# A change to a kernel

A Trainium2 kernel in Tile. Each change is traced through the code before it is run; then its result is given, and at the end why.

## The inputs

From the reference program:

~~~python
D_MODEL = 1024
BATCH = 1
SEQ = 512
DEPTH = 1
CHUNK = 64
HGRN_WIDTH = D_MODEL // 2
CONV_WIDTH = D_MODEL - HGRN_WIDTH
HGRN_EXPAND = 128
HGRN_HEADS = HGRN_WIDTH // HGRN_EXPAND
HGRN_HEAD_V = HGRN_WIDTH // HGRN_HEADS
CONV_KERNEL = 31
IN_COLS = 4 * HGRN_WIDTH + 2 * CONV_WIDTH
N_EXPERTS = 16
N_EXPERT_GROUPS = 4
EXPERTS_PER_GROUP = N_EXPERTS // N_EXPERT_GROUPS
TOP_K = 2
D_EXPERT = D_MODEL // 2
ALPHA = (2 * DEPTH) ** 0.25
BETA = (8 * DEPTH) ** -0.25
EPS = 1e-5
kernel_name = "hybrid_hgrn2_conformer_conv_grouped_moe_deepnorm"
_first_inputs = setup_inputs
_narrow_inputs = setup_inputs
~~~

The reference program's inputs, by name, type and shape:

~~~text
x: float32 [1, 512, 1024]
c: float32 [1, 1024]
ada_w: float32 [1, 1024, 6144]
ada_b: float32 [1, 6144]
w_in: float32 [1, 1024, 3072]
b_in: float32 [1, 3072]
hgrn_lb: float32 [1, 512]
hgrn_norm_w: float32 [1, 128]
conv_w: float32 [1, 31, 512]
conv_b: float32 [1, 512]
conv_ln_g: float32 [1, 512]
conv_ln_b: float32 [1, 512]
w_out: float32 [1, 1024, 1024]
b_out: float32 [1, 1024]
ln1_g: float32 [1, 1024]
ln1_b: float32 [1, 1024]
router_w: float32 [1024, 16]
router_bias: float32 [16]
w_gate: float32 [1, 16, 1024, 512]
w_up: float32 [1, 16, 1024, 512]
w_down: float32 [1, 16, 512, 1024]
ln2_g: float32 [1, 1024]
ln2_b: float32 [1, 1024]
~~~

## The kernel

This version passes the check below. Parts that the changes do not touch are left out, as marked.

~~~python
import math
from contextlib import ExitStack
from types import SimpleNamespace
import concourse.bass as bass
import concourse.tile as tile
from concourse import mybir
F32 = mybir.dt.float32
F32R = mybir.dt.float32r
F16 = mybir.dt.float16
BF16 = mybir.dt.bfloat16
I32 = mybir.dt.int32
AF = mybir.ActivationFunctionType
OP = mybir.AluOpType
AX = mybir.AxisListType
ET = mybir.EngineType
PSUM = bass.MemoryType.PSUM
# ... lines 17 to 20 left out
ALPHA = 2.0 ** 0.25
EPS = 1e-5
def bcast_rows(ap, n, parts=128):
    return bass.AP(tensor=ap.tensor, offset=ap.offset, ap=[[0, parts], [1, n]])
def router(nc, tc, K, work, psum, lg_ps):
    v, g, s = nc.vector, nc.gpsimd, nc.scalar
    sg = work.tile([128, 4, 16], F32, name="sg")
    for t in range(4):
        s.activation(sg[:, t, :], lg_ps[t], AF.Sigmoid)
    sb = work.tile([128, 4, 4, 4], F32, name="sb")
    sb16 = sb.rearrange("p t g e -> p t (g e)")
    v.tensor_tensor(sb16, sg, K.rbias[:, None, :].to_broadcast([128, 4, 16]), op=OP.add)
# ... lines 33 to 36 left out
    for d in (1, 2, 3):
        n = 4 - d
        v.tensor_tensor(cmp[:, :, :n], sbm[:, :, d:], sbm[:, :, :n], op=OP.is_gt)
        v.tensor_tensor(rank[:, :, :n], rank[:, :, :n], cmp[:, :, :n], op=OP.add)
        v.tensor_tensor(rank[:, :, d:], rank[:, :, d:], cmp[:, :, :n], op=OP.subtract)
# ... lines 42 to 46 left out
    v.tensor_reduce(gs.rearrange("p t g -> p (t g)"), tmp, axis=AX.X, op=OP.add)
    gm = work.tile([128, 4], F32, name="gm")
    v.tensor_reduce(gm, gs, axis=AX.X, op=OP.max)
    eq = work.tile([128, 4, 4], F32, name="eq")
    v.tensor_tensor(eq, gs, gm[:, :, None].to_broadcast([128, 4, 4]), op=OP.is_equal)
    v.tensor_tensor(eq, eq, K.gcode[:, None, :].to_broadcast([128, 4, 4]), op=OP.mult)
    v.tensor_reduce(gm, eq, axis=AX.X, op=OP.max)
    v.tensor_tensor(eq, eq, gm[:, :, None].to_broadcast([128, 4, 4]), op=OP.is_equal)
    v.tensor_tensor(sel, sel, eq.rearrange("p t g -> p (t g)")[:, :, None].to_broadcast([128, 16, 4]), op=OP.mult)
# ... lines 56 to 62 left out
    v.tensor_tensor(code, sel3, K.eidx[:, None, :].to_broadcast([128, 4, 16]), op=OP.mult)
    hi = work.tile([128, 4], F32, name="hi")
    v.tensor_reduce(hi, code, axis=AX.X, op=OP.max)
    sel1 = work.tile([128, 4, 16], F32, name="sel1")
    v.tensor_tensor(sel1, code, hi[:, :, None].to_broadcast([128, 4, 16]), op=OP.is_equal)
# ... lines 68 to 70 left out
    v.tensor_reduce(ws[:, 0, :], wv, axis=AX.X, op=OP.add)
    v.tensor_tensor(wv, sel1, sg, op=OP.mult)
    v.tensor_reduce(ws[:, 1, :], wv, axis=AX.X, op=OP.add)
# ... lines 74 to 76 left out
    v.tensor_tensor(ws[:, 0, :], ws[:, 0, :], ws[:, 1, :], op=OP.subtract)
# ... lines 78 to 86 left out
    v.tensor_tensor(K.cnt, cnt, K.ebase, op=OP.subtract)
    pos = work.tile([128, 4, 16], F32, name="pos")
    v.tensor_tensor(pos, car, pc[:, 0, :].rearrange("p (t e) -> p t e", t=4), op=OP.add)
    slot = work.tile([128, 2, 4], F32, name="slot")
    ps_ = work.tile([128, 4, 16], F32, name="ps_")
    v.tensor_tensor(ps_, sel3, pos, op=OP.mult)
    v.tensor_reduce(slot[:, 0, :], ps_, axis=AX.X, op=OP.add)
    v.tensor_tensor(ps_, sel1, pos, op=OP.mult)
    v.tensor_reduce(slot[:, 1, :], ps_, axis=AX.X, op=OP.add)
    v.tensor_tensor(slot[:, 0, :], slot[:, 0, :], slot[:, 1, :], op=OP.subtract)
    v.tensor_copy(K.slot, slot)
    for n, iot, dst, nc_ in ((32, K.iota32, K.dst32, 256), (64, K.iota64, K.dst64, 128)):
        parts = 128 // n
        loi = work.tile([128, 2, 4], I32, name="loi", bufs=2)
        lo = work.tile([128, 2, 4], F32, name="lo", bufs=2)
        col = work.tile([128, 2, 4], F32, name="col", bufs=2)
        v.tensor_scalar(loi, K.slot, n - 1, None, op0=OP.bitwise_and)
        v.tensor_copy(lo, loi)
        v.tensor_tensor(col, slot, lo, op=OP.subtract)
        pi = psum.tile([128, nc_], F32, name="pi")
        i = 0
        for k in range(2):
            for t in range(4):
                oh = work.tile([128, 128], F16, name="oh", bufs=3)
                v.tensor_scalar(oh, iot, lo[:, k, t:t + 1], None, op0=OP.is_equal)
                rh = work.tile([128, nc_], F16, name=f"rh{n}", bufs=3)
                v.tensor_scalar(rh, K.iotac[:, 0:256:n // 32], col[:, k, t:t + 1], K.tokc[:, k, t:t + 1],
                                op0=OP.is_equal, op1=OP.mult)
                nc.tensor.matmul(pi, oh, rh, start=i == 0, stop=i == 7)
                i += 1
        tc_ = parts / 4.0
        pad = work.tile([128, nc_], F32, name=f"pad{n}")
        v.tensor_scalar(pad, pi, 0.0, K.pad32 if n == 32 else K.pad64, op0=OP.is_equal, op1=OP.mult)
        if n == 32:
            v.scalar_tensor_tensor(dst, pi, K.qm4, pad, op0=OP.add, op1=OP.add)
            v.tensor_scalar(K.idx, dst, 2047, None, op0=OP.bitwise_and)
        else:
            half = work.tile([128, nc_], F32, name="half")
            v.tensor_scalar(half, pi, 0.5, K.hm2, op0=OP.mult, op1=OP.add)
            v.tensor_tensor(dst, half, pad, op=OP.add)
def moe_consts(nc, K, C, W):
    v, g = nc.vector, nc.gpsimd
    io = W.tile([128, 256], I32, name="io")
    g.iota(io[:, :128], pattern=[[1, 128]], base=0, channel_multiplier=-1)
    K.ident = C.tile([128, 128], F32, name="ident")
    v.tensor_scalar(K.ident, io[:, :128], 0.0, None, op0=OP.is_equal)
    K.tri = C.tile([128, 128], BF16, name="tri")
    v.tensor_scalar(K.tri, io[:, :128], 0.0, None, op0=OP.is_gt)
    K.onesb = C.tile([128, 128], BF16, name="onesb")
# ... lines 136 to 151 stand in the diff
    K.tokc = C.tile([128, 2, 4], F32, name="tokc")
    v.tensor_copy(K.tokc, io4)
    io5 = W.tile([128, 1], I32, name="io5")
    g.iota(io5, pattern=[[0, 1]], base=0, channel_multiplier=1)
    K.qm4 = C.tile([128, 1], F32, name="qm4")
    K.hm2 = C.tile([128, 1], F32, name="hm2")
    K.pad32 = C.tile([128, 1], F32, name="pad32")
    K.pad64 = C.tile([128, 1], F32, name="pad64")
    for q in range(4):
        v.memset(K.qm4[32 * q:32 * q + 32], float(q - 4))
        v.memset(K.hm2[32 * q:32 * q + 32], float(q // 2 - 2))
    v.tensor_copy(K.pad32, io5)
    v.tensor_copy(K.pad64, io5)
    v.tensor_scalar(K.pad32, K.pad32, K.qm4, 4096.0, op0=OP.subtract, op1=OP.add)
    v.tensor_scalar(K.pad64, K.pad64, K.hm2, 2048.0, op0=OP.subtract, op1=OP.add)
    K.gcode = C.tile([128, 4], F32, name="gcode")
    K.rank0 = C.tile([128, 16, 4], F32, name="rank0")
    K.eidx = C.tile([128, 16], F32, name="eidx")
    K.ebase = C.tile([128, 16], F32, name="ebase")
# ... lines 171 to 176 left out
    K.rbias = C.tile([128, 16], F32, name="rbias")
    K.wk = C.tile([128, 2, 4], F32, name="wk")
    K.slot = C.tile([128, 2, 4], I32, name="slot_i")
    K.cnt = C.tile([128, 16], I32, name="cnt_i")
    K.rexp = C.tile([128, 4], F32, name="rexp")
    v.memset(K.rexp, -0.5)
def moe_tables(K, C):
    K.idx = C.tile([128, 256], I32, name="idx_i")
    K.dst32 = C.tile([128, 256], I32, name="dst32")
    K.dst64 = C.tile([128, 128], I32, name="dst64")
    K.g2q = C.tile([128, 256], F32, name="g2q")
    K.g2h = C.tile([128, 512], F32, name="g2h")
def moe_loads(nc, K, wp, w_gate, w_up, w_down):
    def load(e):
        gu, dn = [], []
        for k in range(8):
# ... lines 193 to 195 left out
            gu.append(w)
        for f in range(4):
            w = wp.tile([128, 1024], F32, name="wt")
            nc.sync.dma_start(w, w_down[e, f * 128:(f + 1) * 128, :])
            dn.append(w)
        return gu, dn
    return load
def moe(nc, tc, K, work, psum, wload, wpre, u2d, ysd):
    v, g, s, pe = nc.vector, nc.gpsimd, nc.scalar, nc.tensor
    u2q = u2d.rearrange("t (q c) -> (t q) c", q=4)
    W = dict(wpre)
    XE = [work.tile([128, 256], F32, name=f"xe{i}", bufs=1) for i in range(4)]
    HB = [work.tile([128, 256], F32, name=f"hb{i}", bufs=1) for i in range(4)]
    def gather(e, b):
        xg = work.tile([128, 256], F32, name="xg", bufs=6) if b < 2 else XE[b % 4]
        c = e * 16 + b
        g.indirect_dma_start(out=xg, out_offset=None, in_=u2q,
                             in_offset=bass.IndirectOffsetOnAxis(ap=K.idx[:, c:c + 1], axis=0))
        return xg
    def gu(e, b, xgs, hb):
# ... lines 216 to 219 left out
        pt = psum.tile([128, 2, 4, m], F32, name="pt", bufs=2)
        for i, xg in enumerate(xgs):
            for c in range(2):
                pe.transpose(pt[:, c, :, 32 * i:32 * i + 32], xg[:, c * 128:(c + 1) * 128], K.ident)
        xT = work.tile([128, 2, 4, m], F32, name="xT", bufs=2)
        v.tensor_copy(xT, pt)
        pg = psum.tile([128, 2, cw], F32, name="pg", bufs=2)
        wgu = W[e][0]
# ... lines 228 to 232 left out
        sl = work.tile([128, cw], F32, name="sl", bufs=2)
        s.activation(sl, pg[:, 0, :], AF.Silu)
        h = HB[hb][:, :cw]
        v.tensor_tensor(h, pg[:, 1, :], sl, op=OP.mult)
        return e, b, n, hb
    def dn(e, b, n, hb):
# ... lines 239 to 242 left out
        ph = psum.tile([128, n, 128], F32, name="ph", bufs=2)
        for c in range(n):
            pe.transpose(ph[:, c, :], h[:, c * 128:(c + 1) * 128], K.ident)
        hT = work.tile([128, n, 128], F32, name="hT", bufs=2)
        v.tensor_copy(hT, ph)
        dw = 1024 // nt
        po = psum.tile([128, dw], F32, name="po", bufs=2)
        wd = W[e][1]
        for f in range(4):
            j, c = divmod(f, n)
            for q in range(nt):
                pe.matmul(po[m * q:m * q + m, :], hT[:, c, j * m:j * m + m], wd[f][:, dw * q:dw * q + dw],
                          start=f == 0, stop=f == 3)
        o = work.tile([128, dw], F32, name="o", bufs=2)
        v.tensor_tensor(o, po, K.g2q if n == 1 else K.g2h, op=OP.mult)
        dst, c = (K.dst32, e * 16 + b) if n == 1 else (K.dst64, e * 8 + b // 2)
        g.indirect_dma_start(out=ysd.rearrange("r (q c) -> (r q) c", c=dw),
                             out_offset=bass.IndirectOffsetOnAxis(ap=dst[:, c:c + 1], axis=0), in_=o, in_offset=None)
    engines = (ET.PE, ET.Activation, ET.DVE, ET.Pool)
    def extras(e, first, second):
        n_e = nc.values_load(K.cnt[0:1, e:e + 1], engines=engines, min_val=0, max_val=512)
        def level(b, prev, xgs):
            hb = next(i for i in (0, 1) if i != prev[3])
# ... lines 266 to 287 left out
    for e in range(NE):
        if e + 2 < NE:
            if e + 2 not in W:
                W[e + 2] = wload(e + 2)
# ... lines 292 to 295 left out
def layer_stats(nc, K, work, z, n, tag):
    v = nc.vector
    st = work.tile([128, n // 512, 6], F32, name=tag + "st", bufs=2)
    for i in range(n // 512):
        v.bn_stats(st[:, i, :], z[:, i * 512:(i + 1) * 512])
    mv = work.tile([128, 3], F32, name=tag + "mv", bufs=2)
    v.bn_aggr(mv[:, 0:2], st.rearrange("p a b -> p (a b)"))
    v.tensor_scalar(mv[:, 1:2], mv[:, 1:2], EPS, None, op0=OP.add)
    nc.gpsimd.tensor_tensor(mv[:, 2:3], mv[:, 1:2], K.rexp[:, 0:1], op=OP.pow)
    return mv[:, 0:1], mv[:, 2:3]
def tail(nc, tc, K, work, ysd, out):
    v, g = nc.vector, nc.gpsimd
    rows = []
    for k in range(2):
        for t in range(4):
            r = work.tile([128, 1024], F32, name=f"r{k}", bufs=2)
            nc.sync.dma_start(r, ysd[k * 512 + t * 128:k * 512 + (t + 1) * 128, :])
            rows.append(r)
    for t in range(4):
        z = K.x1a[:, t, :]
        v.scalar_tensor_tensor(z, rows[t], K.wk[:, 0, t:t + 1], z, op0=OP.mult, op1=OP.add)
    for t in range(4):
        z = K.x1a[:, t, :]
        v.scalar_tensor_tensor(z, rows[4 + t], K.wk[:, 1, t:t + 1], z, op0=OP.mult, op1=OP.add)
        mean, rstd = layer_stats(nc, K, work, z, 1024, "f")
        y = work.tile([128, 1024], F32, name="yo", bufs=2)
        v.scalar_tensor_tensor(y, z, mean, K.ln2g, op0=OP.subtract, op1=OP.mult)
        v.scalar_tensor_tensor(y, y, rstd, K.ln2b, op0=OP.mult, op1=OP.add)
        nc.sync.dma_start(out[t * 128:(t + 1) * 128, :], y)
NCH = 8
# ... lines 326 to 334 stand in the diff
    rows = W.tile([128, 128], F32, name="rows")
    v.memset(rows, 0.0)
    names = [("b_in", 24), ("conv_b", 4), ("conv_ln_g", 4), ("conv_ln_b", 4), ("c", 8)]
    r = 0
    K.c0 = {}
    for nm, n in names:
        nc.gpsimd.dma_start(rows[r:r + n, :], I[nm].rearrange("o (r c) -> (o r) c", c=128))
        K.c0[nm] = r
        r += n
    pt = psum.tile([128, 512], F32, name="ms", bufs=4)
    nc.tensor.transpose(pt[:, :128], rows, K.ident)
    K.cols = C.tile([128, 64], F32, name="cols")
    v.tensor_copy(K.cols, pt[:, :64])
    cw = W.tile([31, 512], F32, name="cw")
    nc.gpsimd.dma_start(cw, I["conv_w"][0])
    pw = psum.tile([128, 512], F32, name="ms", bufs=4)
    for m in range(4):
        nc.tensor.transpose(pw[:, m * 31:(m + 1) * 31], cw[:, m * 128:(m + 1) * 128], K.ident[:31, :31])
    K.convw = C.tile([128, 4, 31], F32, name="convw")
    v.tensor_copy(K.convw.rearrange("p m j -> p (m j)"), pw[:, :124])
    K.nbf = C.tile([128, 4], F32, name="nbf")
    v.tensor_scalar(K.nbf, K.cols[:, 4:8], -1.0, None, op0=OP.mult)
def col(K, nm, i):
    c = K.c0[nm] + i
    return K.cols[:, c:c + 1]
def mixer(nc, tc, K, I, psum, A, modd, spill, u2d):
    v, g, s, pe = nc.vector, nc.gpsimd, nc.scalar, nc.tensor
    def ms():
        return psum.tile([128, 512], F32, name="ms", bufs=4)
    def pj():
        return psum.tile([128, 512], F32, name="pj", bufs=4)
    def t2():
        return A.tile([128, 512], F32, name="t2", bufs=T2)
    def q4():
        return A.tile([128, 1024], F32, name="q4", bufs=Q4)
    def q4pair():
        a = [q4() for _ in range(2)]
        return [a[i // 2][:, (i % 2) * 512:(i % 2 + 1) * 512] for i in range(4)]
    def w4():
        return A.tile([128, 1024], F32, name="w4", bufs=W4)
    cond = A.tile([128, 8], F32, name="cond")
    cc = K.cols[:, K.c0["c"]:K.c0["c"] + 8]
    s.activation(cond, cc, AF.Sigmoid)
    v.tensor_tensor(cond, cond, cc, op=OP.mult)
    condr = A.tile([128, 8, 32], F32, name="condr")
    v.tensor_copy(condr, cond[:, :, None].to_broadcast([128, 8, 32]))
    X = K.X
    U = A.tile([128, 16, 512], F32R, name="U")
    ab = I["ada_b"]
    def ada_steps(part, pa):
        for k in range(8):
            for hf in range(2):
                w = w4()
                c0 = part * 2048 + hf * 1024
                nc.sync.dma_start(w, I["ada_w"][k * 128:(k + 1) * 128, c0:c0 + 1024])
                for jj in range(2):
                    j = hf * 2 + jj
                    pe.matmul(pa[32 * j:32 * j + 32, :], condr[:, k, :], w[:, jj * 512:(jj + 1) * 512],
                              start=k == 0, stop=k == 7)
                yield
    def ada_bias(part):
        b_ = t2()
        g.dma_start(b_, bass.AP(tensor=ab.tensor, offset=ab.offset + part * 2048, ap=[[512, 4], [0, 32], [1, 512]]))
        return b_
    x_t = I["x"].rearrange("(t p) d -> t p d", p=128)
    xns = []
    for t in range(4):
        xt = q4()
        nc.sync.dma_start(xt, x_t[t])
        xns.append(xt)
    for t in range(4):
        mean, rstd = layer_stats(nc, K, A, xns[t], 1024, "x")
        v.tensor_scalar(xns[t], xns[t], mean, rstd, op0=OP.subtract, op1=OP.mult)
    for k in range(8):
        p = pj()
        for t in range(4):
            pe.transpose(p[:, t * 128:(t + 1) * 128], xns[t][:, k * 128:(k + 1) * 128], K.ident)
        s.activation(X[:, k, :], p, AF.Copy)
    pa = ms()
    for _ in ada_steps(0, pa):
        pass
    bias1 = ada_bias(0)
    mrow = t2()
    v.tensor_tensor(mrow, pa, bias1, op=OP.add)
    pm = ms()
    for c in range(4):
        pe.transpose(pm[:, c * 128:(c + 1) * 128], mrow[:, c * 128:(c + 1) * 128], K.ident)
    mcol = A.tile([128, 4, 4], F32, name="mcol")
    v.tensor_copy(mcol, pm.rearrange("p (c j r) -> p c j r", c=4, j=4)[:, :, :, 0])
    v.tensor_scalar(mcol[:, :, 2:4], mcol[:, :, 2:4], 1.0, None, op0=OP.add)
    for k in range(8):
        sh, sc = mcol[:, k % 4, k // 4:k // 4 + 1], mcol[:, k % 4, 2 + k // 4:3 + k // 4]
# ... lines 427 to 508 stand in the diff
        v.scalar_tensor_tensor(q_[h], pq[h], col(K, "b_in", h), sgm, op0=OP.add, op1=OP.mult)
    dec = A.tile([128, 4, NCH], F32, name="dec")
    ext = A.tile([128, 4, 2, NCH], F32, name="ext")
    def decays(h):
        b = bs[h]
        bf = b.rearrange("p c i -> p (c i)")
# ... lines 515 to 555 stand in the diff
                          for x in (p, q_[h], SC[h], K.cmask4))
        for t in range(4):
            sl = slice(t * 128, (t + 1) * 128)
            pe.matmul(p5[:, t, :, 1, :], kk_[h][:, sl], q5[:, t, :, 1, :], start=True, stop=True)
            for c in range(2):
                r = t * 128 + c * 64
                pe.matmul(p[64 * c:64 * c + 32, r:r + 32], kk_[h][:, r:r + 32], q_[h][:, r:r + 32], start=True, stop=True)
        for c in range(2):
# ... lines 564 to 580 stand in the diff
            sl = slice(t * 128, (t + 1) * 128)
# ... lines 582 to 588 stand in the diff
                pu = ms()
            t, r = c // 2, (c % 2) * 64
            u_ = pu[:, (c % 4) * 128:(c % 4 + 1) * 128]
            pe.matmul(u_, kT[r:r + 64, t * 128:(t + 1) * 128], vt[t][r:r + 64, h * 128:(h + 1) * 128],
                      start=True, stop=True)
            if c == 0:
# ... lines 595 to 602 stand in the diff
            pe.matmul(p[:, sl], SC[h][:, sl], vt[t][:, h * 128:(h + 1) * 128], start=True, stop=False,
                      skip_group_check=True)
            for i in range(2):
                c = 2 * t + i
# ... lines 607 to 618 stand in the diff
                                   so[t][:, h * 128:(h + 1) * 128], op0=OP.mult, op1=OP.mult)
        return ha
    def turn(h, ha):
# ... lines 622 to 656 stand in the diff
        v.tensor_tensor(mr, pa, b_, op=OP.add)
# ... lines 658 to 684 stand in the diff
    for nm, src in (("bo", I["b_out"]), ("g1", modd[0:2, :]), ("sh2", modd[2:4, :]), ("sc2", modd[4:6, :]),
                    ("l1g", I["ln1_g"]), ("l1b", I["ln1_b"])):
        bc[nm] = q4()
        g.dma_start(bc[nm], bcast_rows(src, 1024))
    g.tensor_tensor(bc["bo"], bc["bo"], bc["g1"], op=OP.mult)
# ... lines 690 to 737 stand in the diff
            for k in range(4):
                kk = hf * 4 + k
                pe.transpose(p[:, k * 128:(k + 1) * 128], u2[:, kk * 128:(kk + 1) * 128], K.ident)
            s.activation(uT[:, hf * 4:hf * 4 + 4, :], p.rearrange("p (k j) -> p k j", k=4), AF.Copy)
        pl = ms()
# ... lines 743 to 749 stand in the diff
    with tc.If(flag > 0):
        for h in range(4):
            v.memset(SC[h], 0.0)
        for h in range(4):
            bqk = []
            for i in range(3):
                t_ = t2()
                g.dma_start(t_, spill[i, h])
                bqk.append(t_)
            b, q, k = bqk
            for lv in range(7):
                x_ = t2()
                if lv:
                    n = 1 << (lv - 1)
                    nb = 256 // n
                    bv, qv, kv, xv = (t_.rearrange("p (b u n) -> p b u n", u=2, n=n) for t_ in (b, q, k, x_))
                    mid = bv[:, :, 0, n - 1:n].to_broadcast([128, nb, n])
                    v.tensor_tensor(xv[:, :, 1, :], bv[:, :, 1, :], mid, op=OP.subtract)
                    v.tensor_tensor(xv[:, :, 0, :], mid, bv[:, :, 0, :], op=OP.subtract)
                    s.activation(x_, x_, AF.Exp)
                    v.tensor_tensor(xv[:, :, 1, :], xv[:, :, 1, :], qv[:, :, 1, :], op=OP.mult)
                    v.tensor_tensor(xv[:, :, 0, :], xv[:, :, 0, :], kv[:, :, 0, :], op=OP.mult)
                    left = right = x_
                else:
                    left, right = k, q
                p = ms()
                for t in range(4):
                    sl = slice(t * 128, (t + 1) * 128)
                    pe.matmul(p[:, sl], left[:, sl], right[:, sl], start=True, stop=True)
                v.copy_predicated(SC[h].rearrange("p (t j) -> p t j", t=4), K.lmask[:, lv, None, :].to_broadcast([128, 4, 128]),
                                  p.rearrange("p (t j) -> p t j", t=4))
def mix_consts(nc, K, C, W):
    v, g = nc.vector, nc.gpsimd
    K.smask = C.tile([128, 512], BF16, name="smask")
    v.memset(K.smask, 1.0)
    v.memset(K.smask.rearrange("p (c i) -> p c i", i=64)[:, :, 0:1], 0.0)
    st = W.tile([128, 3, 128], I32, name="st")
    g.iota(st[:, 0, :], pattern=[[0, 128]], base=0, channel_multiplier=1)
    g.iota(st[:, 1, :], pattern=[[1, 128]], base=0, channel_multiplier=0)
    v.tensor_tensor(st[:, 2, :], st[:, 0, :], st[:, 1, :], op=OP.bitwise_xor)
# ... lines 790 to 796 stand in the diff
    for lv in range(1, 7):
        v.tensor_scalar(sh, st[:, 2, :], lv - 1, None, op0=OP.logical_shift_right)
        v.scalar_tensor_tensor(K.lmask[:, lv, :], sh, 1.0, lt, op0=OP.is_equal, op1=OP.mult)
        v.tensor_tensor(K.cmask, K.cmask, K.lmask[:, lv, :], op=OP.max)
    K.cmask4 = C.tile([128, 512], mybir.dt.uint8, name="cmask4")
    v.tensor_copy(K.cmask4.rearrange("p (t j) -> p t j", t=4), K.cmask[:, None, :].to_broadcast([128, 4, 128]))
    K.bvo = C.tile([128, 2, 512], F32, name="bvo")
    K.nw = C.tile([128, 128], F32, name="nw")
    K.lg = C.tile([128, 4, 16], F32, name="lg")
def hybrid(tc, ctx, I, out):
    nc = tc.nc
    K = SimpleNamespace()
    modd = nc.dram_tensor("modd", (8, 512), F32, kind="Internal").ap()
    spill = nc.dram_tensor("spill", (3, 4, 128, 512), F32, kind="Internal").ap()
    u2d = nc.dram_tensor("u2d", (T, D), F32, kind="Internal").ap()
    ysd = nc.dram_tensor("ysd", (2 * T + 64, D), F32, kind="Internal").ap()
    C = ctx.enter_context(tc.tile_pool(name="C", bufs=1))
    K.X = C.tile([128, 8, 512], F32, name="X")
    with tc.tile_pool(name="ps", bufs=1, space=PSUM) as ps:
        with tc.tile_pool(name="W", bufs=1) as W:
            moe_consts(nc, K, C, W)
            mix_consts(nc, K, C, W)
            load_smalls(nc, K, C, W, ps, I)
        b = I["b_in"]
# ... lines 821 to 827 stand in the diff
        moe_tables(K, tb)
        nc.gpsimd.dma_start(K.g2q, bass.AP(tensor=modd.tensor, offset=modd.offset + 6 * 512, ap=[[256, 4], [0, 32], [1, 256]]))
        nc.gpsimd.dma_start(K.g2h, bass.AP(tensor=modd.tensor, offset=modd.offset + 6 * 512, ap=[[512, 2], [0, 64], [1, 512]]))
        load = moe_loads(nc, K, wp, I["w_gate"][0], I["w_up"][0], I["w_down"][0])
        pre = {0: load(0), 1: load(1)}
        with tc.tile_pool(name="rp", bufs=1, space=PSUM) as rp, tc.tile_pool(name="rw", bufs=1) as rw:
            router(nc, tc, K, rw, rp, [K.lg[:, t, :] for t in range(4)])
        with tc.tile_pool(name="mp", bufs=1, space=PSUM) as mp, tc.tile_pool(name="mw", bufs=1) as mw:
            moe(nc, tc, K, mw, mp, load, pre, u2d, ysd)
    with tc.tile_pool(name="tw", bufs=1) as tw:
        K.ln2g = tw.tile([128, D], F32, name="ln2g")
        K.ln2b = tw.tile([128, D], F32, name="ln2b")
        nc.scalar.dma_start(K.ln2g, bcast_rows(I["ln2_g"], D))
        nc.scalar.dma_start(K.ln2b, bcast_rows(I["ln2_b"], D))
        tail(nc, tc, K, tw, ysd, out)
_INS = ["x", "c", "ada_w", "ada_b", "w_in", "b_in", "hgrn_norm_w", "conv_w", "conv_b", "conv_ln_g", "conv_ln_b",
        "w_out", "b_out", "ln1_g", "ln1_b", "router_w", "router_bias", "w_gate", "w_up", "w_down", "ln2_g", "ln2_b"]
def kernel(**inputs):
    import numpy as _np
    import concourse.bacc as _bacc
    from concourse.bass_utils import run_bass_kernel_spmd as _run
    nc = _bacc.Bacc("TRN2", target_bir_lowering=False, num_devices=1)
    arrays, I = {}, {}
    for name in _INS:
        a = _np.ascontiguousarray(inputs[name])
        arrays[f"in_{name}_dram"] = a
        I[name] = nc.dram_tensor(f"in_{name}_dram", a.shape, mybir.dt.from_np(a.dtype), kind="ExternalInput").ap()
    for name in ("x", "ada_w", "w_in", "w_out"):
        I[name] = I[name][0]
    out = nc.dram_tensor("out_0_dram", (1, T, D), F32, kind="ExternalOutput").ap()
    with tile.TileContext(nc) as tc:
        with ExitStack() as ctx:
            hybrid(tc, ctx, I, out[0])
    r = _run(nc, [arrays], core_ids=[0])
    return r.results[0]["out_0_dram"]
~~~

## The check

Each version is built for the chip and then run in the instruction-level simulator with its race detector on. The run must end, and the outputs must be finite and agree with the reference within bounds. A version can fail by a data race, a semaphore race, a deadlock, NaN or inf, wrong values, a read of memory that it has not written, or a refusal by the build. The simulator fills memory that was never written with NaN and refuses most reads of bytes that still belong to an earlier tile. Tile gives a tile its slot at its first write; tiles of one tag take their slots in the order in which the code first writes them, while other ready work may be reordered; a deadlock over slots is found when the kernel is built. The race detector takes semaphore waits and drains, with what follows from them, as order. Queue order serves between TensorE's matmuls and transposes, except in the row-tile case below; on another engine it does not order a compute instruction's write after an earlier compute instruction's read, whatever the distance. It also counts as data races, when nothing orders them, two engines on one PSUM bank and 32-partition quadrant, reads included; two matmuls from different row tiles of one tiling mode into one bank and quadrant; and two Pool instructions in which different Q7 cores both read or both write the same 16 partitions, the cores being counted from each operand's start partition. A wait on an engine's compute instruction covers its earlier compute instructions. Most reads of SBUF or PSUM bytes last written under another tensor's name are refused, padding included.

## Change 1, to the kernel above

~~~diff
--- before.py
+++ after.py
@@ -136,16 +136,16 @@
     v.memset(K.onesb, 1.0)
     io2 = W.tile([128, 256], I32, name="io2")
     g.iota(io2, pattern=[[32, 256]], base=0, channel_multiplier=0)
-    K.iota256 = C.tile([128, 256], F32, name="iota256")
+    K.iota256 = C.tile([128, 256], F16, name="iota256")
     v.tensor_copy(K.iota256, io2)
     K.iotac = K.iota256
     io6 = W.tile([128, 2, 64], I32, name="io6")
     g.iota(io6, pattern=[[0, 2], [1, 64]], base=0, channel_multiplier=0)
-    K.iota64 = C.tile([128, 128], F32, name="iota64")
+    K.iota64 = C.tile([128, 128], F16, name="iota64")
     v.tensor_copy(K.iota64, io6.rearrange("p a b -> p (a b)"))
     io3 = W.tile([128, 4, 32], I32, name="io3")
     g.iota(io3, pattern=[[0, 4], [1, 32]], base=0, channel_multiplier=0)
-    K.iota32 = C.tile([128, 128], F32, name="iota32")
+    K.iota32 = C.tile([128, 128], F16, name="iota32")
     v.tensor_copy(K.iota32, io3.rearrange("p a b -> p (a b)"))
     io4 = W.tile([128, 2, 4], I32, name="io4")
     g.iota(io4, pattern=[[2048, 2], [512, 4]], base=4, channel_multiplier=4)
@@ -326,9 +326,9 @@
 Q4 = 11
 T2 = 8
 W4 = 4
-WB = 4
-NACT = 7
-CB = 3
+WB = 3
+NACT = 8
+SB = 4
 LIM = 80.0
 def load_smalls(nc, K, C, W, psum, I):
     v = nc.vector
@@ -427,82 +427,111 @@
         s.activation(U[:, k, :], X[:, k, :], AF.Identity, bias=sh, scale=sc)
         v.tensor_scalar(X[:, k, :], X[:, k, :], sc, sh, op0=OP.mult, op1=OP.add)
         v.tensor_tensor(U[:, 8 + k, :], X[:, k, :], U[:, k, :].bitcast(F32), op=OP.subtract)
-    def wstep(src, eng=None):
-        raw = w4().rearrange("p (k n) -> p k n", k=2)
-        nc.sync.dma_start(raw, src.rearrange("(k p) n -> p k n", p=128))
-        H = A.tile([128, 2, 512], F32R, name="wH", bufs=WB)
-        L = A.tile([128, 2, 512], F32R, name="wL", bufs=WB)
-        s.activation(H, raw, AF.Copy)
-        (eng or g).tensor_tensor(L, raw, H.bitcast(F32), op=OP.subtract)
-        return H, L
-    w_in = I["w_in"]
-    fill = []
-    def filler(n=1):
-        for _ in range(n):
-            while fill:
-                try:
-                    next(fill[0])
-                    break
-                except StopIteration:
-                    fill.pop(0)
-    def project(gi, channel_major):
+    w_in, w_out = I["w_in"], I["w_out"]
+    srcs = [w_in[st * 256:(st + 1) * 256, gi * 512:(gi + 1) * 512] for gi in (4, 5, 1, 0, 2, 3) for st in range(4)]
+    srcs += [w_out[st * 256:(st + 1) * 256, n * 512:(n + 1) * 512] for n in range(2) for st in range(4)]
+    raws, parts = {}, {}
+    ahead = [26]
+    def fetch(i):
+        if i < ahead[0] and i not in raws:
+            raws[i] = w4().rearrange("p (k n) -> p k n", k=2)
+            nc.sync.dma_start(raws[i], srcs[i].rearrange("(k p) n -> p k n", p=128))
+    def split(i, eng=None):
+        if i < len(srcs) and i not in parts:
+            fetch(i)
+            if i == 31:
+                H, L = (A.tile([128, 1024], F32, name="w4", bufs=W4).bitcast(F32R).rearrange("p (k n) -> p k n", k=2)
+                        for _ in range(2))
+            else:
+                H = A.tile([128, 2, 512], F32R, name="wH", bufs=WB)
+                L = A.tile([128, 2, 512], F32R, name="wL", bufs=WB)
+            s.activation(H, raws[i], AF.Copy)
+            (eng or g).tensor_tensor(L, raws[i], H.bitcast(F32), op=OP.subtract)
+            parts[i] = H, L
+    def step(i, out, channel_major):
+        split(i + 2)
+        fetch(i + 4)
+        H, L = parts[i]
+        for kk in range(2):
+            k = (i % 4) * 2 + kk
+            for m in range(4):
+                sl = slice(m * 128, (m + 1) * 128)
+                if channel_major:
+                    prods = ((H[:, kk, sl], U[:, k, :]), (H[:, kk, sl], U[:, 8 + k, :]), (L[:, kk, sl], U[:, k, :]))
+                else:
+                    prods = ((U[:, k, sl], H[:, kk, :]), (U[:, k, sl], L[:, kk, :]), (U[:, 8 + k, sl], H[:, kk, :]))
+                for j, (x, y) in enumerate(prods):
+                    pe.matmul(out[m], x, y, start=k == 0 and j == 0, stop=k == 7 and j == 2)
+    dve, act = [], []
+    def fill(nd, na):
+        for q, n in ((dve, nd), (act, na)):
+            for _ in range(min(n, len(q))):
+                q.pop(0)()
+    def project(gi, channel_major, between=None, nd=0, na=0):
         out = [pj() for _ in range(4)]
         for st in range(4):
-            H, L = wstep(w_in[st * 256:(st + 1) * 256, gi * 512:(gi + 1) * 512])
-            for kk in range(2):
-                k = st * 2 + kk
-                for m in range(4):
-                    sl = slice(m * 128, (m + 1) * 128)
-                    if channel_major:
-                        prods = ((H[:, kk, sl], U[:, k, :]), (H[:, kk, sl], U[:, 8 + k, :]), (L[:, kk, sl], U[:, k, :]))
-                    else:
-                        prods = ((U[:, k, sl], H[:, kk, :]), (U[:, k, sl], L[:, kk, :]), (U[:, 8 + k, sl], H[:, kk, :]))
-                    for i, (a, b) in enumerate(prods):
-                        pe.matmul(out[m], a, b, start=k == 0 and i == 0, stop=k == 7 and i == 2)
-            filler()
+            step(gi * 4 + st, out, channel_major)
+            if between:
+                between(st)
+            fill(nd, na)
         return out
+    for i in range(4):
+        fetch(i)
+    split(0, v)
+    split(1)
     ap_ = A.tile([128, 4, 542], F32, name="apad")
-    v.memset(ap_[:, :, 0:30], 0.0)
+    g.memset(ap_[:, :, 0:30], 0.0)
     ca = []
-    for m, p in enumerate(project(4, True)):
+    for m, p in enumerate(project(0, True)):
         t_ = A.tile([128, 512], F32, name="cv", bufs=4)
         s.activation(t_, p, AF.Identity, bias=col(K, "b_in", 16 + m))
         ca.append(t_)
-    for m, p in enumerate(project(5, True)):
+    for m, p in enumerate(project(1, True)):
         sgm = t2()
         s.activation(sgm, p, AF.Sigmoid, bias=col(K, "b_in", 20 + m))
         v.tensor_tensor(ap_[:, m, 30:542], ca[m], sgm, op=OP.mult)
     acc = [A.tile([128, 512], F32, name="cv", bufs=4) for _ in range(4)]
-    def conv(m):
-        nd = 31 - NACT
-        part = A.tile([128, 512], F32, name="cpart", bufs=2)
-        for j in range(nd, 31):
-            pr = part if j == nd else t2()
+    part = [A.tile([128, 512], F32, name="cpart", bufs=4) for _ in range(4)]
+    nd = 31 - NACT
+    def conv_act(m, j):
+        def f():
+            pr = part[m] if j == nd else t2()
             s.activation(pr, ap_[:, m, j:j + 512], AF.Copy, scale=K.convw[:, m, j:j + 1])
             if j > nd:
-                g.tensor_tensor(part, part, pr, op=OP.add)
-        v.tensor_scalar(acc[m], ap_[:, m, 0:512], K.convw[:, m, 0:1], col(K, "conv_b", m), op0=OP.mult, op1=OP.add)
-        for j in range(1, nd):
-            v.scalar_tensor_tensor(acc[m], ap_[:, m, j:j + 512], K.convw[:, m, j:j + 1], acc[m], op0=OP.mult, op1=OP.add)
-        v.tensor_tensor(acc[m], acc[m], part, op=OP.add)
+                g.tensor_tensor(part[m], part[m], pr, op=OP.add)
+        return f
+    def conv_dve(m, j):
+        def f():
+            w = K.convw[:, m, j:j + 1]
+            if j == 0:
+                v.tensor_scalar(acc[m], ap_[:, m, 0:512], w, col(K, "conv_b", m), op0=OP.mult, op1=OP.add)
+            else:
+                v.scalar_tensor_tensor(acc[m], ap_[:, m, j:j + 512], w, acc[m], op0=OP.mult, op1=OP.add)
+        return f
+    for m in range(4):
+        dve += [conv_dve(m, j) for j in range(nd)]
+        act += [conv_act(m, j) for j in range(nd, 31)]
     kk_ = q4pair()
     q_ = q4pair()
     bs = []
-    pf = project(1, True)
+    pf = project(2, True, nd=6, na=2)
     for h in range(4):
         s.activation(kk_[h], pf[h], AF.Sigmoid, bias=K.nbf[:, h:h + 1], scale=-1.0)
+    fa = []
     for h in range(4):
         a_ = t2()
         s.activation(a_, pf[h], AF.Abs, bias=col(K, "b_in", 4 + h))
-        f_ = t2()
+        f_ = A.tile([128, NCH, 64], F32, name="bb", bufs=4).rearrange("p c i -> p (c i)")
         v.tensor_scalar(f_, pf[h], col(K, "b_in", 4 + h), 0.0, op0=OP.add, op1=OP.min)
+        fa.append((a_, f_))
+    def logs(h):
+        a_, f_ = fa[h]
         s.activation(a_, a_, AF.Exp, scale=-1.0)
         s.activation(a_, a_, AF.Ln, bias=1.0)
-        v.tensor_tensor(f_, f_, a_, op=OP.subtract)
-        b = A.tile([128, NCH, 64], F32, name="bb", bufs=4)
-        v.tensor_tensor_scan(b.rearrange("p c i -> p (c i)"), K.smask, f_, 0.0, op0=OP.mult, op1=OP.add)
-        bs.append(b)
-    pq = project(0, True)
+        v.tensor_tensor(a_, f_, a_, op=OP.subtract)
+        v.tensor_tensor_scan(f_, K.smask, a_, 0.0, op0=OP.mult, op1=OP.add)
+        bs.append(f_.rearrange("p (c i) -> p c i", c=NCH))
+    pq = project(3, True, between=logs, nd=5, na=2)
     for h in range(4):
         sgm = t2()
         s.activation(sgm, pq[h], AF.Sigmoid, bias=col(K, "b_in", h))
@@ -515,41 +544,41 @@
         nc.sync.dma_start(spill[0, h], bf)
         nc.sync.dma_start(spill[1, h], q_[h])
         nc.sync.dma_start(spill[2, h], kk_[h])
-        ef = t2()
-        s.activation(ef, bf, AF.Exp)
-        v.tensor_copy(dec[:, h, :], ef.rearrange("p (c i) -> p c i", c=NCH)[:, :, 63])
-        g.tensor_tensor(X[:, h, :], q_[h], ef, op=OP.mult)
         df = t2()
         d = df.rearrange("p (c i) -> p c i", c=NCH)
         v.tensor_tensor(d, b, b[:, :, 31:32].to_broadcast([128, NCH, 64]), op=OP.subtract)
         v.tensor_copy(ext[:, h, 0, :], d[:, :, 0])
         v.tensor_scalar(ext[:, h, 1, :], d[:, :, 63], -1.0, None, op0=OP.mult)
+        ef = t2()
+        s.activation(ef, bf, AF.Exp)
+        e3 = t2()
+        s.activation(e3, df, AF.Exp)
+        s.activation(df, df, AF.Exp, scale=-1.0)
         e2f = t2()
         v.tensor_tensor(e2f.rearrange("p (c i) -> p c i", c=NCH), b[:, :, 63:64].to_broadcast([128, NCH, 64]), b,
                         op=OP.subtract)
         s.activation(e2f, e2f, AF.Exp)
+        g.tensor_tensor(X[:, h, :], q_[h], ef, op=OP.mult)
+        v.tensor_copy(dec[:, h, :], ef.rearrange("p (c i) -> p c i", c=NCH)[:, :, 63])
         g.tensor_tensor(X[:, 4 + h, :], kk_[h], e2f, op=OP.mult)
-        e3 = t2()
-        s.activation(e3, df, AF.Exp)
         v.tensor_tensor(q_[h], q_[h], e3, op=OP.mult)
-        s.activation(df, df, AF.Exp, scale=-1.0)
         v.tensor_tensor(kk_[h], kk_[h], df, op=OP.mult)
-    for h in range(4):
-        decays(h)
+    vt = q4pair()
+    pv = project(4, False, between=decays, nd=4, na=2)
+    for t, p in enumerate(pv):
+        v.tensor_tensor(vt[t], p, K.bvo[:, 0, :], op=OP.add)
     exm = A.tile([128, 1], F32, name="exm")
     v.tensor_reduce(exm, ext.rearrange("p a b c -> p (a b c)"), axis=AX.X, op=OP.max)
-    px = ms()
-    pe.transpose(px[0:1, 0:128], exm, K.ident)
     exr = A.tile([1, 1], F32, name="exr")
-    v.tensor_reduce(exr, px[0:1, 0:128], axis=AX.X, op=OP.max)
     bad = A.tile([1, 1], I32, name="bad")
-    v.tensor_scalar(bad, exr, LIM, None, op0=OP.is_gt)
-    vt = q4pair()
-    for t, p in enumerate(project(2, False)):
-        v.tensor_tensor(vt[t], p, K.bvo[:, 0, :], op=OP.add)
+    def check():
+        px = ms()
+        pe.transpose(px[0:1, 0:128], exm, K.ident)
+        v.tensor_reduce(exr, px[0:1, 0:128], axis=AX.X, op=OP.max)
+        v.tensor_scalar(bad, exr, LIM, None, op0=OP.is_gt)
     SC = q4pair()
     for h in range(4):
-        g.memset(SC[h], 0.0)
+        v.memset(SC[h], 0.0)
     def scores(h):
         p = ms()
         p5, q5, m5, c5 = (x.rearrange("p (t c u i) -> p t c u i", c=2, u=2, i=32)
@@ -564,17 +593,7 @@
             v.copy_predicated(m5[:, :, c, 1, :], c5[:, :, c, 1, :], p5[:, :, c, 1, :])
             rows = slice(64 * c, 64 * c + 32)
             v.copy_predicated(m5[rows, :, c, 0, :], c5[rows, :, c, 0, :], p5[rows, :, c, 0, :])
-    so = q4pair()
-    for t, p in enumerate(project(3, False)):
-        v.tensor_tensor(so[t], p, K.bvo[:, 1, :], op=OP.add)
-        sgm = t2()
-        s.activation(sgm, so[t], AF.Sigmoid)
-        g.tensor_tensor(so[t], so[t], sgm, op=OP.mult)
-        g.tensor_tensor(so[t].rearrange("p (h j) -> p h j", h=4), so[t].rearrange("p (h j) -> p h j", h=4),
-                        K.nw[:, None, :].to_broadcast([128, 4, 128]), op=OP.mult)
-    def put_h(i, p):
-        s.activation(U[:, i, :], p, AF.Copy)
-        v.tensor_tensor(U[:, 8 + i, :], p, U[:, i, :].bitcast(F32), op=OP.subtract)
+    SS = {}
     def states(h):
         pk = ms()
         for t in range(4):
@@ -582,7 +601,9 @@
             pe.transpose(pk[:, sl], X[:, 4 + h, sl], K.ident)
         kT = t2()
         s.activation(kT, pk, AF.Copy)
-        S = A.tile([128, 7, 128], F32, name="S", bufs=2)
+        return kT
+    def states2(h, kT):
+        S = A.tile([128, 7, 128], F32, name="S", bufs=SB)
         pu = None
         for c in range(7):
             if c % 4 == 0:
@@ -595,8 +616,29 @@
                 v.tensor_copy(S[:, 0, :], u_)
             else:
                 v.scalar_tensor_tensor(S[:, c, :], S[:, c - 1, :], dec[:, h, c:c + 1], u_, op0=OP.mult, op1=OP.add)
-        return S
-    def outputs(h, S):
+        SS[h] = S
+    kTs = {}
+    def heads(st):
+        kTs[st] = states(st)
+        scores(st)
+        if st == 0:
+            check()
+        states2(st, kTs[st])
+    po = project(5, False, between=heads, nd=1, na=2)
+    so = q4pair()
+    for t, p in enumerate(po):
+        v.tensor_tensor(so[t], p, K.bvo[:, 1, :], op=OP.add)
+        sgm = t2()
+        s.activation(sgm, so[t], AF.Sigmoid)
+        g.tensor_tensor(so[t], so[t], sgm, op=OP.mult)
+        g.tensor_tensor(so[t].rearrange("p (h j) -> p h j", h=4), so[t].rearrange("p (h j) -> p h j", h=4),
+                        K.nw[:, None, :].to_broadcast([128, 4, 128]), op=OP.mult)
+    general(nc, tc, K, A, ms, bad, spill, SC, t2)
+    def put_h(i, p):
+        s.activation(U[:, i, :], p, AF.Copy)
+        v.tensor_tensor(U[:, 8 + i, :], p, U[:, i, :].bitcast(F32), op=OP.subtract)
+    def outputs(h):
+        S = SS[h]
         p = ms()
         for t in range(4):
             sl = slice(t * 128, (t + 1) * 128)
@@ -607,12 +649,16 @@
                 if c:
                     pe.matmul(p[64 * i:64 * i + 64, sl], X[:, h, c * 64:(c + 1) * 64], S[:, c - 1, :],
                               start=False, stop=i == 1, skip_group_check=True)
+        return p
+    def rms(h, p):
         sq = t2()
         s.activation(sq, p, AF.Square)
         r_ = A.tile([128, 2, 4], F32, name="rr", bufs=2)
         v.tensor_reduce(r_[:, 0, :], sq.rearrange("p (t j) -> p t j", t=4), axis=AX.X, op=OP.add)
         v.tensor_scalar(r_[:, 0, :], r_[:, 0, :], 1.0 / 128, EPS, op0=OP.mult, op1=OP.add)
         g.tensor_tensor(r_[:, 1, :], r_[:, 0, :], K.rexp, op=OP.pow)
+        return r_
+    def gated(h, p, r_):
         ha = t2().rearrange("p (t j) -> p t j", t=4)
         for t in range(4):
             v.scalar_tensor_tensor(ha[:, t, :], p[:, t * 128:(t + 1) * 128], r_[:, 1, t:t + 1],
@@ -622,35 +668,9 @@
         pt = ms()
         for t in range(4):
             pe.transpose(pt[:, t * 128:(t + 1) * 128], ha[:, t, :], K.ident)
-        put_h(h, pt)
-    def conv_norm():
-        cn = []
-        for t in range(4):
-            p = ms()
-            for m in range(4):
-                pe.transpose(p[:, m * 128:(m + 1) * 128], acc[m][:, t * 128:(t + 1) * 128], K.ident)
-            st = A.tile([128, 6], F32, name="cst", bufs=2)
-            v.bn_stats(st, p)
-            mv = A.tile([128, 3], F32, name="cmv", bufs=2)
-            v.bn_aggr(mv[:, 0:2], st)
-            v.tensor_scalar(mv[:, 1:2], mv[:, 1:2], EPS, None, op0=OP.add)
-            g.tensor_tensor(mv[:, 2:3], mv[:, 1:2], K.rexp[:, 0:1], op=OP.pow)
-            c_ = t2()
-            v.tensor_scalar(c_, p, mv[:, 0:1], mv[:, 2:3], op0=OP.subtract, op1=OP.mult)
-            cn.append(c_)
-        for m in range(4):
-            p = ms()
-            for t in range(4):
-                pe.transpose(p[:, t * 128:(t + 1) * 128], cn[t][:, m * 128:(m + 1) * 128], K.ident)
-            ga, be = col(K, "conv_ln_g", m), col(K, "conv_ln_b", m)
-            sgm = t2()
-            s.activation(sgm, p, AF.Sigmoid, bias=be, scale=ga)
-            l_ = t2()
-            v.tensor_scalar(l_, p, ga, be, op0=OP.mult, op1=OP.add)
-            v.tensor_tensor(l_, l_, sgm, op=OP.mult)
-            put_h(4 + m, l_)
+        return pt
     def ada_rest(i):
-        pa = ms()
+        pa = pj()
         yield from ada_steps(i + 1, pa)
         b_ = ada_bias(i + 1)
         mr = t2()
@@ -658,27 +678,62 @@
         for j in range(4):
             g.dma_start(modd[i * 4 + j:i * 4 + j + 1, :], mr[32 * j:32 * j + 1, :])
         yield
+    def ada_chain():
+        for i in range(2):
+            yield from ada_rest(i)
+    adas = ada_chain()
+    def more_ada(n):
+        for _ in range(n):
+            next(adas, None)
+    ph, rh, hh = {}, {}, {}
     for h in range(4):
-        scores(h)
-    for m in range(CB):
-        conv(m)
-    general(nc, tc, K, A, ms, bad, spill, SC, t2)
-    fill += [ada_rest(0), ada_rest(1)]
-    S = {0: states(0), 1: states(1)}
-    has = {}
-    for h in range(4):
-        has[h] = outputs(h, S[h])
-        filler(4)
-        if h + 2 < 4:
-            S[h + 2] = states(h + 2)
+        ph[h] = outputs(h)
+        rh[h] = rms(h, ph[h])
+        fill(6, 3)
+        more_ada(3)
         if h:
-            turn(h - 1, has[h - 1])
-        filler(4)
-    turn(3, has[3])
-    for m in range(CB, 4):
-        conv(m)
-    filler(100)
-    conv_norm()
+            hh[h - 1] = gated(h - 1, ph[h - 1], rh[h - 1])
+            pt = turn(h - 1, hh[h - 1])
+            more_ada(2)
+            put_h(h - 1, pt)
+    hh[3] = gated(3, ph[3], rh[3])
+    more_ada(4)
+    put_h(3, turn(3, hh[3]))
+    fill(200, 200)
+    for m in range(4):
+        v.tensor_tensor(acc[m], acc[m], part[m], op=OP.add)
+    more_ada(100)
+    cn = []
+    for t in range(4):
+        p = ms()
+        for m in range(4):
+            pe.transpose(p[:, m * 128:(m + 1) * 128], acc[m][:, t * 128:(t + 1) * 128], K.ident)
+        st = A.tile([128, 6], F32, name="cst", bufs=2)
+        v.bn_stats(st, p)
+        mv = A.tile([128, 3], F32, name="cmv", bufs=2)
+        v.bn_aggr(mv[:, 0:2], st)
+        v.tensor_scalar(mv[:, 1:2], mv[:, 1:2], EPS, None, op0=OP.add)
+        g.tensor_tensor(mv[:, 2:3], mv[:, 1:2], K.rexp[:, 0:1], op=OP.pow)
+        cn.append((p, mv))
+    for t in range(4):
+        p, mv = cn[t]
+        c_ = t2()
+        v.tensor_scalar(c_, p, mv[:, 0:1], mv[:, 2:3], op0=OP.subtract, op1=OP.mult)
+        cn[t] = c_
+    ahead[0] = len(srcs)
+    fetch(26)
+    fetch(27)
+    for m in range(4):
+        p = ms()
+        for t in range(4):
+            pe.transpose(p[:, t * 128:(t + 1) * 128], cn[t][:, m * 128:(m + 1) * 128], K.ident)
+        ga, be = col(K, "conv_ln_g", m), col(K, "conv_ln_b", m)
+        sgm = t2()
+        s.activation(sgm, p, AF.Sigmoid, bias=be, scale=ga)
+        l_ = t2()
+        v.tensor_scalar(l_, p, ga, be, op0=OP.mult, op1=OP.add)
+        v.tensor_tensor(l_, l_, sgm, op=OP.mult)
+        put_h(4 + m, l_)
     xz = X.rearrange("p (t a) n -> p t (a n)", t=4)
     nc.sync.dma_start(xz, I["x"].rearrange("(t p) d -> p t d", p=128))
     bc = {}
@@ -690,48 +745,39 @@
     g.tensor_scalar(bc["sc2"], bc["sc2"], 1.0, 0.0, op0=OP.add, op1=OP.add)
     for t in range(4):
         v.scalar_tensor_tensor(xz[:, t, :], xz[:, t, :], ALPHA, bc["bo"], op0=OP.mult, op1=OP.add)
-    w_out = I["w_out"]
-    def out_mm(p, t, k, H, L):
-        sl = slice(t * 128, (t + 1) * 128)
-        for i, (a, b) in enumerate(((U[:, k, sl], H), (U[:, k, sl], L), (U[:, 8 + k, sl], H))):
-            pe.matmul(p, a, b, start=k == 0 and i == 0, stop=k == 7 and i == 2)
     def residual(t, n, p, eng):
         ns = slice(n * 512, (n + 1) * 512)
         y = t2()
         v.tensor_tensor(y, p, bc["g1"][:, ns], op=OP.mult)
         eng.tensor_tensor(xz[:, t, ns], xz[:, t, ns], y, op=OP.add)
-    p0 = [pj() for _ in range(4)]
-    for st in range(4):
-        H, L = wstep(w_out[st * 256:(st + 1) * 256, 0:512])
-        for kk in range(2):
-            for t in range(4):
-                out_mm(p0[t], t, st * 2 + kk, H[:, kk, :], L[:, kk, :])
+    rw = A.tile([128, 8, 16], F32, name="rw")
+    g.dma_start(rw, I["router_w"].rearrange("(k p) e -> p k e", p=128))
+    p0 = project(6, False)
     for t in range(4):
         residual(t, 0, p0[t], g)
-    rw = A.tile([128, 8, 16], F32, name="rw")
-    g.dma_start(rw, I["router_w"].rearrange("(k p) e -> p k e", p=128))
-    HL = [wstep(w_out[st * 256:(st + 1) * 256, 512:1024]) for st in range(4)]
-    for t in range(4):
-        p = pj()
-        for k in range(8):
-            H, L = HL[k // 2]
-            out_mm(p, t, k, H[:, k % 2, :], L[:, k % 2, :])
-        residual(t, 1, p, v)
+    split(30)
+    split(31)
+    zt = {}
+    def norm1(t):
         z = xz[:, t, :]
-        last = t == 3
         mean, rstd = layer_stats(nc, K, A, z, 1024, "z")
-        def norm(dst, src, mean, rstd, gain, shift):
-            v.scalar_tensor_tensor(dst, src, mean, gain, op0=OP.subtract, op1=OP.mult)
-            if last:
-                v.scalar_tensor_tensor(dst, dst, rstd, shift, op0=OP.mult, op1=OP.add)
-            else:
-                s.activation(dst, dst, AF.Copy, scale=rstd)
-                g.tensor_tensor(dst, dst, shift, op=OP.add)
-        norm(z, z, mean, rstd, bc["l1g"], bc["l1b"])
+        norm(t, z, z, mean, rstd, bc["l1g"], bc["l1b"])
+    def norm(t, dst, src, mean, rstd, gain, shift):
+        v.scalar_tensor_tensor(dst, src, mean, gain, op0=OP.subtract, op1=OP.mult)
+        if t >= 2:
+            v.scalar_tensor_tensor(dst, dst, rstd, shift, op0=OP.mult, op1=OP.add)
+        else:
+            s.activation(dst, dst, AF.Copy, scale=rstd)
+            g.tensor_tensor(dst, dst, shift, op=OP.add)
+    def norm2(t):
+        z = xz[:, t, :]
         mean, rstd = layer_stats(nc, K, A, z, 1024, "z")
         u2 = q4()
-        norm(u2, z, mean, rstd, bc["sc2"], bc["sh2"])
+        norm(t, u2, z, mean, rstd, bc["sc2"], bc["sh2"])
         nc.sync.dma_start(u2d[t * 128:(t + 1) * 128, :], u2)
+        zt[t] = u2
+    def logits(t):
+        u2 = zt[t]
         uT = q4().rearrange("p (k j) -> p k j", k=8)
         for hf in range(2):
             p = ms()
@@ -743,7 +789,24 @@
         for k in range(8):
             pe.matmul(pl[:, :16], uT[:, k, :], rw[:, k, :], start=k == 0, stop=k == 7)
         v.tensor_copy(K.lg[:, t, :], pl[:, :16])
-        s.activation(z, z, AF.Copy, scale=ALPHA)
+        s.activation(xz[:, t, :], xz[:, t, :], AF.Copy, scale=ALPHA)
+    for t in range(4):
+        p = pj()
+        sl = slice(t * 128, (t + 1) * 128)
+        for k in range(8):
+            H, L = parts[28 + k // 2]
+            for j, (x, y) in enumerate(((U[:, k, sl], H[:, k % 2, :]), (U[:, k, sl], L[:, k % 2, :]),
+                                        (U[:, 8 + k, sl], H[:, k % 2, :]))):
+                pe.matmul(p, x, y, start=k == 0 and j == 0, stop=k == 7 and j == 2)
+        residual(t, 1, p, v)
+        norm1(t)
+        if t >= 1:
+            norm2(t - 1)
+        if t >= 2:
+            logits(t - 2)
+    norm2(3)
+    logits(2)
+    logits(3)
 def general(nc, tc, K, A, ms, bad, spill, SC, t2):
     v, g, s, pe = nc.vector, nc.gpsimd, nc.scalar, nc.tensor
     flag = nc.values_load(bad[0:1, 0:1], engines=(ET.PE, ET.Activation, ET.DVE, ET.Pool), min_val=0, max_val=1)
@@ -790,7 +853,7 @@
     lt = W.tile([128, 128], F32, name="lt")
     v.tensor_tensor(lt, st[:, 0, :], st[:, 1, :], op=OP.is_lt)
     K.lmask = C.tile([128, 7, 128], mybir.dt.uint8, name="lmask")
-    K.cmask = C.tile([128, 128], mybir.dt.uint8, name="cmask")
+    K.cmask = W.tile([128, 128], mybir.dt.uint8, name="cmask")
     sh = W.tile([128, 128], I32, name="sh")
     v.tensor_scalar(K.lmask[:, 0, :], st[:, 2, :], 0.0, None, op0=OP.is_equal)
     v.tensor_copy(K.cmask, K.lmask[:, 0, :])
@@ -821,7 +884,7 @@
         nc.gpsimd.dma_start(K.bvo, bass.AP(tensor=b.tensor, offset=b.offset + 1024, ap=[[0, 128], [512, 2], [1, 512]]))
         nc.gpsimd.dma_start(K.nw, bcast_rows(I["hgrn_norm_w"], 128))
         nc.gpsimd.dma_start(K.rbias, bcast_rows(I["router_bias"], 16))
-        with tc.tile_pool(name="A", bufs=1) as A:
+        with tc.tile_pool(name="A", bufs=1) as A, tc.manual_schedule():
             mixer(nc, tc, K, I, ps, A, modd, spill, u2d)
     K.x1a = K.X.rearrange("p (t a) n -> p t (a n)", t=4)
     with tc.tile_pool(name="tb", bufs=1) as tb, tc.tile_pool(name="wp", bufs=36) as wp:
~~~

### Trace

1. The hunks in order.
 - Iota hunk: `iota256`, `iota64`, `iota32` become F16.
 - Constants: `WB` 4→3, `NACT` 7→8, `CB` dropped, `SB = 4` added.
 - Projections: `wstep` becomes `fetch`, `split`, `step` over 32 sources. Tags are `w4`, `wH`, `wL`, and PSUM `pj`.
 - Convolution: it becomes the closure lists `dve` and `act`. Tag `cpart` goes to 4 buffers and `f_` moves to tag `bb`.
 - Decays run inside `project(4, ...)`, and the heads inside `project(5, ...)`. `S` has 4 buffers, and `check` is placed inside `heads(0)`.
 - Outputs, `rms`, `gated`, `turn` are interleaved with the ada chain, whose `pa` moves to `pj`.
 - Conv norm is split into two loops over t. Tags are `ms` (4), `cst` (2), `cmv` (2), `t2`.
 - The output projection uses `parts`; part 31 lives in `w4`. Norms and logits are staggered.
 - `cmask` moves to pool `W`, and the mixer runs under `tc.manual_schedule()`.

2. F16 iotas: are the values exact? `iota256` holds 32·k up to 8160 = 32·255, and 255 fits in an 11-bit significand. The others stop at 63 and 31. `rh` multiplies by `tokc`, whose top is 4 + 508 + 2048 + 1536 = 4096, a multiple of 4, and it was already written to F16. The Trainium skill's VectorE page states that compute is fp32 internally and scalars are read at their own dtype, so mixed F16 and F32 operands are legal. Exact.

3. `w4` with 4 slots: can the prefetch block itself? Raws 0 to 3 fill four slots. `split(0, v)` and `split(1)` read 0 and 1. `step(0)` does `split(2)` then `fetch(4)`, which takes slot 0, already read. A middle trip, `step(12)`: `split(14)`, then `fetch(16)` in the slot of 12, read by `split(12)` at step 10. The last, `step(23)`: `split(25)`, and `fetch(27)` is stopped by `ahead = [26]`. No unsplit raw is left when ada tiles rotate through `w4`. This closes.

4. `wH`/`wL` with 3 slots: step i holds i, i+1 and writes i+2 in the slot of i−1, whose matmuls stand earlier. After step 23, parts 24 and 25 remain. In `project(6, ...)`, step 27 splits 29. Then 28, 29, 30 hold the three slots. Part 31 takes two `w4` slots, those of raws 28 and 29, already split, while raws 30 and 31 hold the other two. The writes go through the F32R view of the same tile, so the name is one. This closes.

5. PSUM: `pj` needs 4 for each projection, and each earlier set is evacuated in the code before the next. `heads` uses `pk`, `p`, `px`, then two `pu`, each read soon after being written. In the output loop at h=1, `ph[1]`, `ph[0]` and `pt` are live, three of four. `pa` uses `pj` after `so` was written. No bank shortage here.

6. `t2` with 8 slots: after `pf`, four `a_` are held and each `act` item takes one more, released by its Pool add. `decays` takes four (`df`, `ef`, `e3`, `e2f`). Both are below 8. `bb` holds four `f_`, and the scan writes in `f_` from `a_`, so input and output differ.

7. Fill counts: `act` has 4·8 = 32 items. The four projections take 8 each, emptying it. `dve` has 4·23 = 92; 24+20+16+4 = 64 go in projections, 24 in the head loop, and the last four in `fill(200, 200)`. Each `acc` and `part` is complete before it is added.

8. Small rings: `rr` has 2 slots. `r_` of h=2 needs that of h=0, whose reader `gated(0, ...)` is at h=1, before `rms(2, ...)`. Fine. `S` has four slots for four heads. `cmask` is read last in the `cmask4` copy while `W` is open.

9. Space for A, in bytes, small tiles rounded to 32: q4 45056, t2 16384, w4 16384, U 32768, wH+wL 24576, condr 1024, apad 8672, cv+cpart+bb 24576, S 14336, rw 512, small tiles about 1152. That is 185440. The printed C tiles come to about 27328. The sum is 212768, against about 208 KiB. Lines 171 to 176 are left out and could hold another tile, so the narrow margin is not certain, but the printed lines fit.

10. Conv norm: is the split into two loops safe with the rings it uses? The first loop has
 `mv = A.tile([128, 3], F32, name="cmv", bufs=2)`, `v.bn_aggr(mv[:, 0:2], st)`, `cn.append((p, mv))`.
 The read `v.tensor_scalar(c_, p, mv[:, 0:1], mv[:, 2:3], ...)` is now in a second loop, after all four trips.
 - t=0: `bn_aggr` takes `cmv` slot 0, and Pool writes column 2.
 - t=1: it takes slot 1.
 - t=2: `bn_aggr` needs slot 0, whose release awaits the t=0 `tensor_scalar`, written in the code after trips 2 and 3.
 - t=3: it needs slot 1 likewise.
 `p` has four `ms` slots, so PSUM is not the limit. `cst` is read by `bn_aggr` in its own trip, so two suffice there. The shortage is four live `mv` on two slots.

11. Can reordering rescue it? Under free scheduling, `tensor_scalar` of t=0 is ready once the Pool `pow` is done, and could be placed ahead of `bn_aggr` of t=2. The mixer, however, is now entered with `tc.manual_schedule()`, whose name and use indicate that the code order is kept. In that order both instructions are on VectorE: `bn_aggr` of t=2 waits for a release depending on a later instruction of the same queue. The Trainium skill's PSUM page calls the VectorE queue strict FIFO, so the later one cannot pass. Nothing outside the queue frees the slot.

12. Remaining places: `bc` has six q4 tiles after the ten pair tiles are finished. `bo` is freed early, and the peak is five plus `zt[2]`, `zt[3]` and `uT`, within 11. `zmv` is read inside each `norm` before the next statistics. `modd` is complete after `more_ada(100)`, before its loads.

13. Weighing: the `cmv` cycle is met on every run that keeps the written order, and it would be found while building. Next comes the narrow space margin. The forecast is a deadlock over the two `cmv` slots; only a schedule that still moves ready VectorE work forward would avoid it.

Verdict before the run: it deadlocks (chance of passing: 17 in 100).

### Result

The version deadlocked.

~~~text
DeadlockException: Deadlock detected!
Tile cmv_2383 (needed by I-2384, InstBNStatsAggregate from kernel.py::714) is waiting for a slot of tag 'cmv' (without tag= or offset=, a tile's tag is its name) of pool 'A' (bufs=2); all of that tag's slots are held by cmv_2361, cmv_2372.
Tile w4_2547 (needed by I-2548, InstDMACopy from kernel.py::438) is waiting for a slot of tag 'w4' (without tag= or offset=, a tile's tag is its name) of pool 'A' (bufs=4); all of that tag's slots are held by w4_2406, w4_2408, w4_2487, w4_2517.
If the tiles on a line above must be live at the same time, raise bufs= for their tag or give some of them another tag.
  line 921, in kernel: with tile.TileContext(nc) as tc:
~~~

## Trying a fix

Steps 10 and 11 found it: `cmv_2361`, `cmv_2372` and `cmv_2383` are the tiles of t=0, 1 and 2, with `bufs=2` and readers in the second loop. The `w4_2547` line follows from it: by order it is raw 30's fetch, awaiting `split(26)` behind the stalled conv norm. Four statistics need room together.

~~~diff
--- before.py
+++ after.py
@@ -705,4 +705,5 @@
     more_ada(100)
     cn = []
+    mvs = A.tile([128, 4, 3], F32, name="cmv")
     for t in range(4):
         p = ms()
@@ -711,5 +712,5 @@
         st = A.tile([128, 6], F32, name="cst", bufs=2)
         v.bn_stats(st, p)
-        mv = A.tile([128, 3], F32, name="cmv", bufs=2)
+        mv = mvs[:, t, :]
         v.bn_aggr(mv[:, 0:2], st)
         v.tensor_scalar(mv[:, 1:2], mv[:, 1:2], EPS, None, op0=OP.add)
~~~

One tile now holds the four statistics in disjoint columns, so no trip needs a slot released by a later reader. It takes 48 bytes, padded to 64, the same as two padded slots, so the total of step 9 stands. In written order `w4` then closes: `split(26)` frees the slot for raw 30. The remaining risk is a later fault hidden by the stall, or the narrow space margin; a pass is more likely. Chance of passing: 77 in 100.

The patched version passed the check.

The run confirms that the shared tile ends the deadlock and that the space suffices with 64 bytes for `cmv`, as two padded slots took; the version was not run on a chip. The patch cures the fault: no trip waits for a `cmv` slot, and the trips use disjoint columns of the one tile. It gives up no part of the change, and the printed rings show no second place to mend.

## Why change 1 failed

The rule that decides the case is in the message: all slots of the tag are held. A slot comes free only after its tile's last reader, and here that reader stands after the trips that need the slot. The kernel before the change also had `bufs=2`, but there the reader stood in the same trip as the allocation, so two slots sufficed.

On a chip. The build stops while the instructions are being ordered, so no program exists and nothing reaches a chip.

The trace in hindsight. The trace's forecast of a deadlock was right, and step 10 decided it. Step 6 is false in "each `act` item takes one more": `pr = part[m] if j == nd else t2()` gives the first of each eight taps no `t2`, so seven do; the conclusion stands. Step 12 puts the `q4` peak at the wrong place: in written order `g1`, `l1g` and `l1b` have had their last readers before `zt[3]` is written, and the five tiles of `bc` are held together with `zt[0]`, `zt[1]` and `uT` in trip t=2. That is eight as well, within 11, so its conclusion stands too. Step 11 rested on a guess from the name of `tc.manual_schedule()`; the result agrees, but whether free scheduling would escape was not run. Step 9 recounts to 212768 bytes, a narrow margin, with left-out lines open. The patched version's total is the same, so its pass settles that the space suffices.

To carry over. When a loop is split so that a tile's last reader moves to a second loop, especially under a manual schedule, count the tiles live at the end of the first loop against that tag's `bufs`, for the small statistics tiles as well as the PSUM ones.
